# A change to a kernel

A Trainium2 kernel in raw Bass. Each change is traced through the code before it is run; then its result is given, and at the end why.

## The inputs

From the reference program:

~~~python
D_MODEL = 1024
BATCH = 1
SEQ = 256
DEPTH = 2
CHUNK = 64
Q_BLOCK = 128
HEAD_DIM = 64
A_HEADS = 8
A_KV_HEADS = 2
A_WINDOW = 128
A_WINDOW_CHUNKS = A_WINDOW // CHUNK
B_HEADS = 8
FORGET_BIAS_INIT = 2.0
C_HEADS = D_MODEL // (2 * HEAD_DIM)
A_Q = A_HEADS * HEAD_DIM
A_KV = A_KV_HEADS * HEAD_DIM
B_W = B_HEADS * HEAD_DIM
EVEN_IN = A_Q + 2 * A_KV + 3 * B_W + B_HEADS
EVEN_MIX = A_Q + B_W
C_QK = 2 * C_HEADS * HEAD_DIM
C_V = C_HEADS * 2 * HEAD_DIM
ODD_IN = 2 * C_QK + C_V
D_FF = 2816
N_EXPERTS = 8
TOP_K = 2
D_FF_EXPERT = 3584
MOE_BLOCK = 256
N_EVEN = (DEPTH + 1) // 2
N_ODD = DEPTH // 2
ALPHA = (2.0 * DEPTH) ** 0.25
BETA = (8.0 * DEPTH) ** -0.25
LN_EPS = 1e-5
RMS_EPS = 1e-5
NEG_INF = -1e30
kernel_name = "hybrid_swa_fox_diffattn_moe_deepnorm"
_drawn_inputs = setup_inputs
def setup_inputs(seed: int = 0) -> dict:
    key = jax.random.key(seed)
    ks = iter(jax.random.split(key, 32))
    def nrm(shape, scale):
        return scale * jax.random.normal(next(ks), shape, jnp.float32)
    D = D_MODEL
    return {
        "x": nrm((BATCH, SEQ, D), 1.0),
        "e_w_in": nrm((N_EVEN, D, EVEN_IN), D ** -0.5),
        "e_b_forget": FORGET_BIAS_INIT + nrm((N_EVEN, B_HEADS), 0.1),
        "e_sinks": nrm((N_EVEN, A_HEADS), 0.5),
        "e_w_out": nrm((N_EVEN, EVEN_MIX, D), BETA * EVEN_MIX ** -0.5),
        "e_ln1_g": 1.0 + nrm((N_EVEN, D), 0.02),
        "e_ln1_b": nrm((N_EVEN, D), 0.02),
        "e_w_gate": nrm((N_EVEN, D, D_FF), D ** -0.5),
        "e_w_up": nrm((N_EVEN, D, D_FF), D ** -0.5),
        "e_w_down": nrm((N_EVEN, D_FF, D), BETA * D_FF ** -0.5),
        "e_ln2_g": 1.0 + nrm((N_EVEN, D), 0.02),
        "e_ln2_b": nrm((N_EVEN, D), 0.02),
        "o_w_in": nrm((N_ODD, D, ODD_IN), D ** -0.5),
        "o_lambda_q1": nrm((N_ODD, HEAD_DIM), 0.1),
        "o_lambda_k1": nrm((N_ODD, HEAD_DIM), 0.1),
        "o_lambda_q2": nrm((N_ODD, HEAD_DIM), 0.1),
        "o_lambda_k2": nrm((N_ODD, HEAD_DIM), 0.1),
        "o_subln_g": 1.0 + nrm((N_ODD, 2 * HEAD_DIM), 0.02),
        "o_w_out": nrm((N_ODD, C_V, D), BETA * C_V ** -0.5),
        "o_ln1_g": 1.0 + nrm((N_ODD, D), 0.02),
        "o_ln1_b": nrm((N_ODD, D), 0.02),
        "o_w_router": nrm((N_ODD, D, N_EXPERTS), D ** -0.5),
        "o_w_gate": nrm((N_ODD, N_EXPERTS, D, D_FF_EXPERT), D ** -0.5),
        "o_w_up": nrm((N_ODD, N_EXPERTS, D, D_FF_EXPERT), D ** -0.5),
        "o_w_down": nrm((N_ODD, N_EXPERTS, D_FF_EXPERT, D), BETA * D_FF_EXPERT ** -0.5),
        "o_ln2_g": 1.0 + nrm((N_ODD, D), 0.02),
        "o_ln2_b": nrm((N_ODD, D), 0.02),
    }
def setup_inputs(seed=0):
    import zlib
    import numpy as np
    out = dict(_drawn_inputs(seed))
    spreads = {}
    factors = {'e_b_forget': 64.0,
     'e_sinks': 8.0,
     'o_lambda_q1': 3.264,
     'o_lambda_k1': 5.007,
     'o_lambda_q2': 3.233,
     'o_lambda_k2': 4.407,
     'o_subln_g': 7.521,
     'o_ln2_g': 7.793,
     'o_ln2_b': 7.844}
    for name, (base, spread) in spreads.items():
        noise = np.random.default_rng([zlib.crc32(name.encode()), seed]).standard_normal(out[name].shape)
        drawn = base * np.exp(spread * noise) if base else spread * noise
        out[name] = __import__('jax').numpy.asarray(drawn.astype(out[name].dtype))
    for name, factor in factors.items():
        out[name] = (out[name] * factor).astype(out[name].dtype)
    return out
~~~

## The kernel

This version passes the check below. Parts that the changes do not touch are left out, as marked.

~~~python
from contextlib import ExitStack
import numpy as np
import concourse.bass as bass
from concourse import mybir
ALU = mybir.AluOpType
ACT = mybir.ActivationFunctionType
AX_X = mybir.AxisListType.X
F32 = mybir.dt.float32
F32R = mybir.dt.float32r
I32 = mybir.dt.int32
P = 128
D = 1024
TOK = 256
TB = TOK // P
KT = D // P
CHUNK = 64
DH = 64
# ... lines 18 to 20 left out
N_EXP = 8
D_FFE = 3584
# ... lines 23 to 25 left out
BIG = 3.0e38
UNIT = 2048
FC = D_FF // 256
EC = D_FFE // 512
U_IN_E, U_OUT, U_FFN, U_IN_O = 10, 4, 3 * FC, 12
K_OUT_E = U_IN_E
K_FFN = K_OUT_E + U_OUT
K_IN_O = K_FFN + U_FFN
K_OUT_O = K_IN_O + U_IN_O
N_DENSE = K_OUT_O + U_OUT
PER_EXP = 6 * EC
SPLIT_AHEAD = 3
# ... lines 38 to 40 left out
SLOTS = 14
assert N_DENSE % DENSE_SLOTS == 0 and PER_EXP % SLOTS == 0
assert N_DENSE % SPLIT_AHEAD == 0 and PER_EXP % SPLIT_AHEAD == 0
FFN_ORDER = []
for _c in range(FC):
    FFN_ORDER += [("gate", _c), ("up", _c)] + ([("down", _c - 1)] if _c else [])
FFN_ORDER.append(("down", FC - 1))
EXP_ORDER = []
for _c in range(EC):
    EXP_ORDER += [("gate", _c, 0), ("gate", _c, 1), ("up", _c, 0), ("up", _c, 1)]
# ... lines 51 to 57 stand in the diff
          ("C", 0, 0), ("C", 0, 1), ("C", 1, 0), ("C", 1, 1)]
# ... lines 59 to 65 stand in the diff
        return c
    if what == "down" and c + 1 < FC - 1:
        return c + 1
    return None
# ... lines 70 to 75 left out
def moe_slot(m):
    s = (m + DENSE_SLOTS) % SLOTS
    return s, (N_DENSE // DENSE_SLOTS if s < DENSE_SLOTS else 0) + m // SLOTS + 1
LAST_SLOT = moe_slot(N_MOE - SLOTS)[0]
TAIL_BANKS = (7, 4, 0, 2)
def trunk(nc, x_in, w_dense, w_moe, cst, bias_cst, vec_rows, sinks, b_forget, lam_rows, subln, w_router, out):
    with ExitStack() as ctx:
        def sb(name, shape, dt=F32):
            return ctx.enter_context(nc.sbuf_tensor(name, shape, dt))
        def sem(name):
            return ctx.enter_context(nc.semaphore(name))
        raw = sb("raw", [P, SLOTS * UNIT])
        whi = sb("whi", [P, SPLIT_AHEAD, UNIT], F32R)
        wlo = sb("wlo", [P, SPLIT_AHEAD, UNIT], F32R)
        x = sb("x", [P, TB, D])
        acc = sb("acc", [P, TB, D])
        xth = sb("xth", [P, KT, TOK], F32R)
        xtl = sb("xtl", [P, KT, TOK], F32R)
# ... lines 94 to 103 stand in the diff
        den = sb("den", [P, 2, 8])
        rec = sb("rec", [P, 2, 8])
        snk = sb("snk", [P, 3, 8])
# ... lines 107 to 109 left out
        stats = sb("stats", [P, TB, 6])
        var = sb("var", [P, 2, 8])
        std = sb("std", [P, 2, 8])
        eps = sb("eps", [P, 1])
        lam = sb("lam", [P, 4])
# ... lines 115 to 120 stand in the diff
        ka = extra[:, 1024:1536].rearrange("p (b t) -> p b t", t=TOK)
        qb = extra[:, 1536:2560].rearrange("p (b t) -> p b t", t=TOK)
        kb = extra[:, 2560:3584].rearrange("p (b t) -> p b t", t=TOK)
        ve = extra[:, 3584:4864].rearrange("p (t n) -> p t n", t=TB)
        fz = extra[:, 5376:5520].rearrange("p (i n) -> p i n", n=16)
        qo = extra[:, 0:2048].rearrange("p (b t) -> p b t", t=TOK)
        ko = extra[:, 2048:4096].rearrange("p (b t) -> p b t", t=TOK)
# ... lines 128 to 133 stand in the diff
            if c < FC - 1:
                return hth[:, :], htl[:, :]
            return (t[:, 0:2, :].rearrange("p k n -> p (k n)") for t in (xth, xtl))
        gb_extra = extra[:, 12288:14336].rearrange("p (i n) -> p i n", i=2)
# ... lines 138 to 150 stand in the diff
        tri = con[:, C_TRI:C_TRI + 128]
        ones = con[:, C_TRI + 128:C_TRI + 256]
        iota = con[:, C_IOTA:C_IOTA + 128]
        revidx = con[:, C_REV:C_REV + 8]
        ps = [ctx.enter_context(nc.psum_tensor(f"ps{i}", [P, 512], F32)) for i in range(8)]
        loaded = [sem(f"loaded{i}") for i in range(SLOTS)]
# ... lines 157 to 160 left out
        gb_in = sem("gain_bias_in")
        hi_rdy = sem("hi_ready")
        lo_rdy = sem("lo_ready")
        w_used = sem("w_used")
        src_rdy = sem("src_ready")
# ... lines 166 to 186 left out
        added = sem("norm_input_ready")
        mean_rdy = sem("mean_ready")
        sq_rdy = sem("head_squares_ready")
        var_rdy = sem("head_variances_ready")
        std_rdy = sem("std_ready")
# ... lines 192 to 204 left out
        flag_rdy = sem("flag_ready")
        m_silu = sem("expert_silu")
        m_h = sem("expert_hidden")
# ... lines 208 to 227 stand in the diff
        def prob_banks(g):
            return (0, 1) if g == 3 else (6, 7)
        def tile_of(t, i):
# ... lines 231 to 249 left out
        def as_rows(t, j):
            return unit(t, j).rearrange("p (k n) -> p k n", k=2)
# ... lines 252 to 257 left out
        def _(sp):
            def load(src, s):
                sp.dma_start(raw[:, s * UNIT:(s + 1) * UNIT], src).then_inc(loaded[s], 16)
            for tb in range(TB):
                sp.dma_start(x[:, tb, :], x_in[0, tb * P:(tb + 1) * P, :]).then_inc(x_here[tb], 16)
            for k in range(N_DENSE):
                if k >= DENSE_SLOTS:
                    sp.wait_ge(lo_rdy, k - DENSE_SLOTS + 1)
                load(w_dense[k], dense_slot(k)[0])
            for m in range(SLOTS):
# ... lines 268 to 274 stand in the diff
            with sp.Fori(0, N_EXP - 1) as e:
                for j in range(PER_EXP):
                    sp.wait_ge(lo_rdy, e * PER_EXP + (N_DENSE + j + 1))
                    load(w_moe[e * PER_EXP + (SLOTS + j)], moe_slot(SLOTS + j)[0])
            for m in range(SLOTS + (N_EXP - 1) * PER_EXP, N_MOE):
                sp.wait_ge(lo_rdy, N_DENSE + m - SLOTS + 1)
                load(w_moe[m], moe_slot(m)[0])
            def store(n):
# ... lines 283 to 293 stand in the diff
                    for j in range(PER_EXP):
                        sp.wait_ge(lo_rdy, e * PER_EXP + (N_DENSE + j + 1))
                        load(w_moe[(e - N_EXP) * PER_EXP + (SLOTS + j)], moe_slot(SLOTS + j)[0])
                for m in range(SLOTS + (N_EXP - 1) * PER_EXP, N_PASS1):
# ... lines 298 to 305 stand in the diff
            pool.dma_start(snk[:, 2, :], b_forget.partition_broadcast(P)).then_inc(small_in, 16)
            pool.dma_start(lam_in, lam_rows[0:3].partition_broadcast(P)).then_inc(small_in, 16)
            pool.dma_start(lam_in2, lam_rows[3].partition_broadcast(P)).then_inc(small_in, 16)
            pool.dma_start(sub_g, subln.partition_broadcast(P)).then_inc(small_in, 16)
            pool.wait_ge(loaded[1], 16)
            pool.dma_start(bias, bias_cst).then_inc(tables_in, 16)
            pool.dma_start(wr_raw, w_router).then_inc(tables_in, 16)
# ... lines 313 to 323 stand in the diff
                pool.nop()
        @block.tensor
        def _(pe):
            mm = pe.matmul
            def three(o, lh, ll, rh, rl, start, stop):
                mm(o, lh, rh, start=start, stop=False)
                mm(o, lh, rl, start=False, stop=False)
                return mm(o, ll, rh, start=False, stop=stop)
            def keep_warm(n, bank, tile=ident):
                for _ in range(n):
                    mm(ps[bank][:, 0:P], tile, tile, start=True, stop=True)
            def turn(t, tiles=range(4)):
                src = acc if t in (1, 4) else x
                for j in tiles:
# ... lines 338 to 341 left out
                    tb, half, bank = tile_of(t, j)
# ... lines 343 to 345 left out
                    elif t == 1:
                        pe.wait_ge(o_ev, 2 * half + tb + 1)
                    else:
                        pe.wait_ge(src_rdy, 2 * (t - 2) + tb + 1)
                    for i in range(4):
                        kt = 4 * half + i
# ... lines 352 to 392 left out
            def scores(g):
                kind, qblk, mp = GROUPS[g]
# ... lines 395 to 508 left out
            def down(c, tb, k):
                h, l = hidden(c)
                mix(k, tb, c == 0, c == FC - 1,
                    lambda r2, tb: h[:, r2 * TOK + tb * P:r2 * TOK + (tb + 1) * P],
                    lambda r2, tb: l[:, r2 * TOK + tb * P:r2 * TOK + (tb + 1) * P])
# ... lines 514 to 520 left out
            for i, (what, c) in enumerate(FFN_ORDER):
# ... lines 522 to 535 left out
                else:
# ... lines 537 to 539 left out
                    r.then_inc(w_used, 1)
# ... lines 541 to 561 left out
            mm(ps[1][0:1, 16:24], ones[:, 0:1], chosen[:, 1, :], start=False, stop=True).then_inc(pos_ps, 1)
            keep_warm(WARM_ROUTE[1], 5)
            def gather(n):
                pe.wait_ge(oh_rdy, n + 1)
                for kt in range(KT):
                    bank = ps[1 if kt < 4 else 3]
                    for tb in range(TB):
# ... lines 569 to 594 stand in the diff
                    if c == 0:
                        pe.wait_ge(sc_acc, e * 4 + 4)
# ... lines 597 to 602 stand in the diff
                    pe.wait_ge(lo_rdy, e * PER_EXP + (N_DENSE + j + 1))
# ... lines 604 to 620 stand in the diff
                        for i in range(4):
                            kt = 4 * half + i
                            r = three(bank[:, :], xth[:, kt, 0:P], xtl[:, kt, 0:P], h[:, i, :], l[:, i, :],
                                      kt == 0, kt == KT - 1)
                    r.then_inc(w_used, 1)
# ... lines 626 to 628 left out
                        scatter(e, 1)
                    if j == 5:
                        pe.wait_ge(sc_acc, e * 4 + 3)
# ... lines 632 to 658 stand in the diff
        def _(act):
            A = act.activation
            def hi(wait, used, j, slot):
                act.wait_ge(loaded[slot], wait)
                if used is not None:
                    act.wait_ge(w_used, used)
                A(unit(whi, j), raw[:, slot * UNIT:(slot + 1) * UNIT], ACT.Copy).then_inc(hi_rdy, 1)
# ... lines 666 to 671 left out
            def turned(t, tiles=range(4)):
                for i in tiles:
                    tb, half, bank = tile_of(t, i)
                    act.wait_ge(xt_ps, 4 * t + i + 1)
                    A(xth[:, 4 * half:4 * half + 4, tb * P:(tb + 1) * P],
                      ps[bank][:, :].rearrange("p (k n) -> p k n", k=4), ACT.Copy).then_inc(xth_rdy, 1)
            chained = [0]
            def link(r):
                chained[0] += 1
                r.then_inc(act_self, 1)
                act.wait_ge(act_self, chained[0])
            def root(i, v, n):
                A(std[:, i, 0:v.shape[1]], v, ACT.Sqrt, bias=eps[:, 0:1], scale=1.0 / n).then_inc(std_rdy, 1)
# ... lines 685 to 694 stand in the diff
                link(A(st[:, 2:3], st[:, 1:2], ACT.Copy, scale=-1.0 / D))
                A(st[:, 3:4], st[:, 0:1], ACT.Identity, bias=st[:, 2:3], scale=-1.0 / D).then_inc(mean_rdy, 1)
            def norm_root(n, tb):
                st = stats[:, tb, :]
                act.wait_ge(mean_rdy, 2 * n + tb + 1)
                link(A(spare[:, 1024:2048], acc[:, tb, :], ACT.Square, bias=st[:, 3:4], accum_out=st[:, 4:5]))
                root(tb, st[:, 4:5], D)
# ... lines 702 to 709 left out
            def exps(g):
                act.wait_ge(neg_rdy, g + 1)
                nk = P * (GROUPS[g][1] + 1)
                for h in range(8):
                    A(S[g % 2][:, h, 0:nk], S[g % 2][:, h, 0:nk], ACT.Exp, bias=negm[:, g % 2, h:h + 1],
                      accum_out=sm[:, g % 4, h:h + 1]).then_inc(e_rdy, 1)
# ... lines 716 to 758 left out
            def evac_odd(i):
# ... lines 760 to 763 left out
                else:
                    blk = 4 * (i // 4) + 2 * (i % 2)
                    if i % 4 < 2:
                        for s in range(2):
                            r = A(qo[:, blk + s, :], b[:, s, :], ACT.Copy,
                                  scale=con[:, C_QS + (blk + s) % 4:C_QS + (blk + s) % 4 + 1])
# ... lines 770 to 779 left out
            for k in range(N_DENSE):
# ... lines 781 to 786 left out
                if K_FFN <= k < K_IN_O:
                    what, c = FFN_ORDER[k - K_FFN]
# ... lines 789 to 808 left out
                if k == 1:
# ... lines 810 to 812 left out
                    A(fz[:, 2, :], fz[:, 2, :], ACT.Exp, scale=-1.0).then_inc(fg_s, 1)
                    act.wait_ge(fg_v, 2)
                    A(fz[:, 4, :], fz[:, 3, :], ACT.Ln).then_inc(fg_s, 1)
                if k == 3:
                    act.wait_ge(tables_in, 2 * 16)
                    A(wrh[:, :, :], wr_raw, ACT.Copy).then_inc(wr_h, 1)
                if k == U_IN_E - 1:
                    even_end()
                if k == K_OUT_O - 1:
                    A(stats[:, 0, 5:6], eps[:, 0:1], ACT.Sqrt)
                    for tb in range(TB):
                        act.wait_ge(o_ps, VALUE_ORDER.index(5 + 2 * tb) + 1)
                        for h, o in enumerate(heads_in_psum(tb)):
                            r = A(spare[:, (8 * tb + h) * P:(8 * tb + h + 1) * P], o, ACT.Square,
                                  accum_out=var[:, tb, h:h + 1])
                        r.then_inc(sq_rdy, 1)
                        act.wait_ge(var_rdy, tb + 1)
                        root(tb, var[:, tb, :], P)
                        turned(4, (2 * tb, 2 * tb + 1))
# ... lines 832 to 881 stand in the diff
                    s, n = moe_slot(N_MOE + j)
                    hi(16 * n, N_DENSE + N_MOE + j - SPLIT_AHEAD + 1, j, s)
                A(r1[3], r1[3], ACT.Silu)
# ... lines 885 to 893 stand in the diff
        def _(dve):
            chained = [0]
            def link(r):
                chained[0] += 1
                r.then_inc(dve_self, 1)
                dve.wait_ge(dve_self, chained[0])
            def lo(count, j, slot):
                dve.wait_ge(hi_rdy, count)
                dve.tensor_tensor(unit(wlo, j), raw[:, slot * UNIT:(slot + 1) * UNIT],
                                  unit(whi, j).bitcast(F32), ALU.subtract).then_inc(lo_rdy, 1)
# ... lines 904 to 908 left out
            def turned(t, tiles=range(4)):
                for i in tiles:
                    tb, half, bank = tile_of(t, i)
                    part = (slice(None), slice(4 * half, 4 * half + 4), slice(tb * P, (tb + 1) * P))
                    dve.wait_ge(xth_rdy, 4 * t + i + 1)
                    dve.tensor_tensor(xtl[part], ps[bank][:, :].rearrange("p (k n) -> p k n", k=4),
                                      xth[part].bitcast(F32), ALU.subtract).then_inc(xtl_rdy, 1)
            def score_max(g):
                kind, qblk, _ = GROUPS[g]
# ... lines 918 to 921 left out
                for i, h in enumerate(SCORE_ORDER):
                    dve.wait_ge(s_ps, 4 * g + i // 2 + 1)
                    bank, c0 = score_at(h)
                    dve.tensor_tensor_reduce(
# ... lines 926 to 928 left out
                        scale=1.0 if kind == "B" else slope(h), scalar=-BIG,
                        op0=ALU.subtract if kind == "B" else ALU.add, op1=ALU.max,
                        accum_out=mx[:, g % 2, h:h + 1]).then_inc(s_max, 1)
# ... lines 932 to 938 left out
            def head_out(g):
                kind, qblk, _ = GROUPS[g]
# ... lines 941 to 997 left out
            def norm_sum(k, n, tb):
                if tb == 0:
                    dve.wait_ge(sum_rdy, n + 1)
                else:
                    dve.wait_ge(w_used, k + 1)
                for h in range(2):
                    c = slice(h * 512, h * 512 + 512)
                    dve.scalar_tensor_tensor(out=acc[:, tb, c], in0=x[:, tb, c], scalar=ALPHA,
                                             in1=yb(tb, h)[:, :], op0=ALU.mult, op1=ALU.add).then_inc(added, 1)
            def norm_end(n, tb, roots, gb):
# ... lines 1008 to 1019 stand in the diff
                norm_end(n, 0, roots, gb_extra)
                norm_sum(k, n, 1)
                norm_end(n, 1, roots, gb_extra)
# ... lines 1023 to 1031 left out
            for k in range(N_DENSE):
# ... lines 1033 to 1038 left out
                if K_FFN <= k < K_IN_O:
                    what, c = FFN_ORDER[k - K_FFN]
                    if what == "up":
                        dve.wait_ge(f_silu, c + 1)
                        dve.tensor_tensor(htmp[:, :], htmp[:, :], ps[2 + c % 2][:, :], ALU.mult).then_inc(f_h, 1)
                    n = hidden_after(what, c)
                    if n is not None:
                        h, l = hidden(n)
                        dve.wait_ge(f_hi, n + 1)
                        dve.tensor_tensor(l, htmp[:, :], h.bitcast(F32), ALU.subtract).then_inc(f_lo, 1)
# ... lines 1049 to 1119 left out
            dve.tensor_copy(lgt[:, :], ps[0][0:8, 0:TOK]).then_inc(lgt_rdy, 1)
# ... lines 1121 to 1126 left out
            dve.tensor_tensor(chosen, oh1, oh2, ALU.add).then_inc(sel_rdy, 1)
# ... lines 1128 to 1139 left out
            link(dve.tensor_scalar(posm[:, :, 0:8], pos, -1.0, None, ALU.add))
            link(dve.tensor_scalar(posm[:, :, 8:16], pos, -1.0 - P, None, ALU.add))
            link(dve.tensor_reduce(r1[4][0:1, 0:1], ps[1][0:1, 16:24], AX_X, ALU.max))
# ... lines 1143 to 1148 stand in the diff
                r.then_inc(oh_rdy, 1)
            def gathered(n):
                dve.wait_ge(ga_hi, n + 1)
# ... lines 1152 to 1156 left out
            def scattered(n, tb):
                for nn in range(2):
                    i = 2 * tb + nn
                    o = acc[:, tb, nn * 512:(nn + 1) * 512]
                    dve.wait_ge(sc_ps, n * 4 + (i + 1))
# ... lines 1162 to 1205 stand in the diff
            with dve.If(more > 0):
# ... lines 1207 to 1218 stand in the diff
def constants():
    c = np.zeros((P, C_END), np.float32)
    c[:, C_ID:C_ID + P] = np.eye(P)
    c[:, C_TRI:C_TRI + P] = np.triu(np.ones((P, P)))
    c[:, C_TRI + P:C_TRI + 2 * P] = 1.0
    for b in range(4):
        for r in range(2):
# ... lines 1226 to 1231 stand in the diff
    b = np.zeros((P, B_END), np.float32)
    for at, valid in ok.items():
        full = np.where(valid, 0.0 if at == B_B else near, -1e30 if at == B_B else -1e34)
# ... lines 1235 to 1243 left out
def dense_stream(e_w_in, e_w_out, e_w_gate, e_w_up, e_w_down, o_w_in, o_w_out):
# ... lines 1245 to 1251 left out
    gate, up, down = col_units(e_w_gate), col_units(e_w_up), row_units(e_w_down)
    part = {"gate": gate, "up": up, "down": down}
    ffn = np.stack([part[what][c] for what, c in FFN_ORDER])
    return np.concatenate([col_units(np.concatenate(cols, axis=1)), row_units(e_w_out), ffn,
                           col_units(o_w_in)[[0, 1, 4, 5, 2, 3, 6, 7, 8, 9, 10, 11]], row_units(o_w_out)])
# ... lines 1257 to 1259 left out
        for j, (what, c, half) in enumerate(EXP_ORDER):
# ... lines 1261 to 1297 left out
~~~

## The check

Each version is built for the chip and then run in the instruction-level simulator with its race detector on. The run must end, and the outputs must be finite and agree with the reference within bounds. A version can fail by a data race, a semaphore race, a deadlock, NaN or inf, wrong values, a read of memory that it has not written, or a refusal by the build. The simulator fills memory that was never written with NaN and refuses most reads of bytes that still belong to an earlier tile.

## Change 1, to the kernel above

~~~diff
--- before.py
+++ after.py
@@ -51,7 +51,7 @@
     if _c:
         EXP_ORDER += [("down", _c - 1, 0), ("down", _c - 1, 1)]
 EXP_ORDER += [("down", EC - 1, 0), ("down", EC - 1, 1)]
-C_ID, C_TRI, C_QS, C_IOTA, C_REV, C_END = 0, 128, 384, 388, 516, 524
+C_ID, C_TRI, C_QS, C_IOTA, C_REV, C_TOK, C_END = 0, 128, 384, 388, 516, 524, 526
 BIAS_W = 384
 B_A, B_B, B_C, B_END = 0, 384, 768, 1152
 GROUPS = [("A", 0, 0), ("A", 1, 0), ("B", 0, 0), ("B", 1, 0),
@@ -59,7 +59,7 @@
 TR_BEFORE = [0]
 for _kind, _qblk, _map in GROUPS:
     TR_BEFORE.append(TR_BEFORE[-1] + (2 * (_qblk + 1) if _kind != "C" or _map == 1 else 0))
-WARM_START, WARM_FIRST, WARM_NORM, WARM_HEADS, WARM_TAIL = 9, 26, 16, 8, 4
+WARM_START, WARM_FIRST, WARM_NORM, WARM_HEADS = 9, 26, 16, 8
 WARM_ROUTE = (12, 16, 10)
 def hidden_after(what, c):
     if what == "up" and c in (0, FC - 1):
@@ -94,10 +94,11 @@
         hth = sb("hth", [P, 512], F32R)
         htl = sb("htl", [P, 512], F32R)
         htmp = sb("htmp", [P, 512])
-        work = sb("work", [P, 1536])
+        work = sb("work", [P, 1280])
         con = sb("con", [P, C_END])
         wrh = sb("wrh", [P, KT, N_EXP], F32R)
         wrl = sb("wrl", [P, KT, N_EXP], F32R)
+        ohot_t = sb("ohot_t", [P, TOK], F32R)
         mx = sb("mx", [P, 2, 8])
         negm = sb("negm", [P, 2, 8])
         sm = sb("sm", [P, 4, 8])
@@ -115,6 +116,8 @@
         posm = sb("posm", [P, TB, 17])
         gates = sb("gates", [P, TB, 17])
         flag = sb("flag", [1, 1], I32)
+        slot_tok = sb("slot_tok", [P, 1], I32)
+        x_rows = nc.dram_tensor("x_rows", (TOK, D), F32, kind="Internal").ap()
         lgt = biasb[0:8, 0, 0:TOK]
         extra = raw[:, DENSE_SLOTS * UNIT:]
         qa = extra[:, 0:1024].rearrange("p (b t) -> p b t", t=TOK)
@@ -128,6 +131,7 @@
         vo = extra[:, 4096:6144].rearrange("p (t n) -> p t n", t=TB)
         S = [extra[:, 6144 + 2048 * i:8192 + 2048 * i].rearrange("p (h n) -> p h n", h=8) for i in range(2)]
         spare = biasb[:, :, :].rearrange("p h n -> p (h n)")
+        xg = spare[:, 2048:3072]
         PT2 = [extra[:, 10240 + 2048 * i:12288 + 2048 * i].rearrange("p (k n) -> p k n", k=2) for i in range(2)]
         PT = 2 * PT2 + [None, PT2[0], None, PT2[1]]
         def hidden(c):
@@ -138,13 +142,23 @@
         gb_last = raw[:, LAST_SLOT * UNIT:(LAST_SLOT + 1) * UNIT].rearrange("p (i n) -> p i n", i=2)
         xo = raw[:, (LAST_SLOT + 1) * UNIT:(LAST_SLOT + 2) * UNIT].rearrange("p (t n) -> p t n", t=TB)
         bias = work[:, 0:B_END]
-        wr_raw = work[:, B_END:B_END + 64].rearrange("p (k n) -> p k n", n=8)
-        sub_g = work[:, B_END + 64:B_END + 192]
-        lam_in = work[:, B_END + 192:B_END + 384].rearrange("p (i n) -> p i n", n=DH)
+        wr_raw = extra[:, 5712:5776].rearrange("p (k n) -> p k n", n=8)
+        sub_g = work[:, B_END:B_END + 128]
+        lam_in = extra[:, 5520:5712].rearrange("p (i n) -> p i n", n=DH)
         lam_in2 = biasb[:, 0, 0:DH]
-        y = work[:, 0:1024]
         ohot = work[:, 1024:1280].rearrange("p (t s) -> p t s", t=TB)
-        ohot_t = work[:, 1280:1536]
+        def out_half(t, nn):
+            return t[:, 4 * nn:4 * nn + 4, P:TOK]
+        def expert_hidden(c, f):
+            if c < EC - 1:
+                return hth[:, f * P:(f + 1) * P], htl[:, f * P:(f + 1) * P]
+            return xth[:, f, P:TOK], xtl[:, f, P:TOK]
+        def expert_hidden_all(c):
+            if c < EC - 1:
+                return [t[:, :].rearrange("p (k n) -> p k n", k=4) for t in (hth, htl)]
+            return [t[:, 0:4, P:TOK] for t in (xth, xtl)]
+        def out_bank(nn):
+            return ps[5 + nn][:, :].rearrange("p (k n) -> p k n", k=4)
         rt = [htmp[:, 16 * i:16 * i + 16].rearrange("p (t n) -> p t n", t=TB) for i in range(16)]
         r1 = [htmp[:, 256 + 2 * i:258 + 2 * i] for i in range(8)]
         ident = con[:, C_ID:C_ID + 128]
@@ -208,20 +222,25 @@
         m_tr = sem("expert_hidden_t_in_psum")
         m_hi = sem("expert_hidden_hi")
         m_lo = sem("expert_hidden_lo")
+        xr_out = sem("x_rows_written")
+        ix_ps = sem("slot_tokens_in_psum")
+        ix_rdy = sem("slot_tokens_ready")
+        ga_in = sem("gathered_rows_in")
         ga_ps = sem("gathered_in_psum")
         ga_hi = sem("gathered_hi")
         ga_lo = sem("gathered_lo")
         oh_rdy = sem("onehot_ready")
         oht_ps = sem("onehot_t_in_psum")
         oht_rdy = sem("onehot_t_ready")
-        ye_rdy = sem("expert_out_ready")
+        ye_rdy = sem("expert_out_hi_ready")
+        yl_rdy = sem("expert_out_lo_ready")
         sc_ps = sem("scattered_in_psum")
         sc_acc = sem("scattered_added")
         dve_self = sem("vector_chain")
         act_self = sem("scalar_chain")
         stored = sem("stored")
         y_half = sem("last_expert_out_first_half_in_psum")
-        yh_rdy = sem("last_expert_out_first_half_ready")
+        y_first = sem("last_expert_out_first_half_ready")
         tail_ps = sem("last_scattered_in_psum")
         tail_acc = sem("last_scattered_added")
         OUT_BANKS = [(0,), (1,), (2,), (3,), None, (0, 1), None, (2, 3)]
@@ -268,7 +287,9 @@
                 if m < DENSE_SLOTS - 1:
                     sp.wait_ge(o_ps, 6)
                 elif m == DENSE_SLOTS - 1:
-                    sp.wait_ge(src_rdy, 8)
+                    for tb in range(TB):
+                        sp.wait_ge(src_rdy, 7 + tb)
+                        sp.dma_start(x_rows[tb * P:(tb + 1) * P, :], x[:, tb, :]).then_inc(xr_out, 16)
                 else:
                     sp.wait_ge(lo_rdy, N_DENSE + m - 2 * DENSE_SLOTS + 1)
                 load(w_moe[m], moe_slot(m)[0])
@@ -283,11 +304,11 @@
                 for tb in range(TB):
                     sp.wait_ge(src_rdy, 9 + 2 * n + tb)
                     sp.dma_start(out[0, tb * P:(tb + 1) * P, :], xo[:, tb, :]).then_inc(stored, 16)
-                sp.wait_ge(stored, 32 * (n + 1))
-            store(0)
             sp.wait_ge(flag_rdy, 1)
             more = sp.value_load(flag[0:1, 0:1], min_val=0, max_val=1)
+            store(0)
             with sp.If(more > 0):
+                sp.wait_ge(stored, 32)
                 for m in range(SLOTS):
                     load(w_moe[m], moe_slot(m)[0])
                 with sp.Fori(N_EXP, 2 * N_EXP - 1) as e:
@@ -298,8 +319,9 @@
                     sp.wait_ge(lo_rdy, N_DENSE + N_MOE + m - SLOTS + 1)
                     load(w_moe[m], moe_slot(m)[0])
                 store(1)
+                sp.wait_ge(stored, 64)
             with sp.Else():
-                sp.nop()
+                sp.wait_ge(stored, 32)
         @block.gpsimd
         def _(pool):
             pool.dma_start(snk[:, 0, :], sinks.partition_broadcast(P)).then_inc(small_in, 16)
@@ -313,11 +335,22 @@
             for n, (s, v) in enumerate(((o_ev, 4), (src_rdy, 2), (o_ps, 6))):
                 pool.wait_ge(s, v)
                 pool.dma_start(gb_extra, vec_rows[n].partition_broadcast(P)).then_inc(gb_in, 16)
+            def gather_rows(n):
+                pool.wait_ge(ix_rdy, n)
+                pool.wait_ge(ga_ps, n)
+                pool.indirect_dma_start(out=xg, out_offset=None, in_=x_rows[:, :],
+                                        in_offset=bass.IndirectOffsetOnAxis(ap=slot_tok[:, 0:1], axis=0),
+                                        bounds_check=TOK - 1, oob_is_err=False).then_inc(ga_in, 16)
+            pool.wait_ge(xr_out, 32)
+            for n in range(1, N_EXP):
+                gather_rows(n)
             pool.wait_ge(lo_rdy, N_DENSE + N_MOE - SLOTS + 1)
             pool.dma_start(gb_last, vec_rows[3].partition_broadcast(P)).then_inc(gb_in, 16)
             pool.wait_ge(flag_rdy, 1)
             more = pool.value_load(flag[0:1, 0:1], min_val=0, max_val=1)
             with pool.If(more > 0):
+                for n in range(N_EXP, 2 * N_EXP + 1):
+                    gather_rows(n)
                 pool.wait_ge(lo_rdy, N_DENSE + N_MOE + N_PASS1)
                 pool.dma_start(gb_last, vec_rows[3].partition_broadcast(P)).then_inc(gb_in, 16)
             with pool.Else():
@@ -569,26 +602,48 @@
                         r = mm(bank[:, (kt % 4) * P:(kt % 4) * P + P], x[:, tb, kt * P:(kt + 1) * P],
                                ohot[:, tb, :], start=tb == 0, stop=tb == TB - 1)
                 r.then_inc(ga_ps, 1)
+            def find_rows(n):
+                pe.wait_ge(oh_rdy, n + 1)
+                pe.wait_ge(oht_rdy, n + 1)
+                for tb in range(TB):
+                    r = mm(ps[7][:, 256:257], ohot[:, tb, :], con[:, C_TOK + tb:C_TOK + tb + 1],
+                           start=tb == 0, stop=tb == TB - 1)
+                r.then_inc(ix_ps, 1)
+            def turn_rows(n):
+                pe.wait_ge(ga_in, n * 16)
+                for kt in range(KT):
+                    bank = ps[1 if kt < 4 else 3]
+                    r = pe.transpose(bank[:, (kt % 4) * P:(kt % 4) * P + P], xg[:, kt * P:(kt + 1) * P], ident)
+                r.then_inc(ga_ps, 1)
             def scatter(n, tb):
                 if tb == 0:
-                    pe.wait_ge(ye_rdy, n + 1)
+                    pe.wait_ge(yl_rdy, n + 1)
                     pe.wait_ge(oht_rdy, n + 1)
                 for nn in range(2):
                     i = 2 * tb + nn
                     if tb == 1:
                         pe.wait_ge(sc_acc, n * 4 + (i - 1))
-                    mm(ps[7 if i % 2 == 0 else 4][:, :], ohot_t[:, tb * P:(tb + 1) * P],
-                       y[:, nn * 512:(nn + 1) * 512], start=True, stop=True).then_inc(sc_ps, 1)
-            def scatter_last(n):
-                pe.wait_ge(oht_rdy, n + 1)
-                for nn in range(2):
-                    if nn == 0:
-                        pe.wait_ge(yh_rdy, n // N_EXP)
+                    bank = ps[7 if i % 2 == 0 else 4]
+                    mm(bank[:, :], ohot_t[:, tb * P:(tb + 1) * P], out_half(xth, nn), start=True, stop=False)
+                    mm(bank[:, :], ohot_t[:, tb * P:(tb + 1) * P], out_half(xtl, nn),
+                       start=False, stop=True).then_inc(sc_ps, 1)
+            def scatter_last(n, nn):
+                if nn == 0:
+                    pe.wait_ge(oht_rdy, n + 1)
+                    if n == N_EXP:
+                        pe.wait_ge(y_first, 1)
                     else:
-                        pe.wait_ge(ye_rdy, n + 1)
-                    for tb in range(TB):
-                        mm(ps[TAIL_BANKS[2 * nn + tb]][:, :], ohot_t[:, tb * P:(tb + 1) * P],
-                           y[:, nn * 512:(nn + 1) * 512], start=True, stop=True).then_inc(tail_ps, 1)
+                        pe.wait_ge(yl_rdy, n + 1)
+                else:
+                    pe.wait_ge(ye_rdy, 2 * n + 1)
+                for tb in range(TB):
+                    mm(ps[TAIL_BANKS[2 * nn + tb]][:, :], ohot_t[:, tb * P:(tb + 1) * P], out_half(xth, nn),
+                       start=True, stop=False)
+                if nn == 1:
+                    pe.wait_ge(yl_rdy, n + 1)
+                for tb in range(TB):
+                    mm(ps[TAIL_BANKS[2 * nn + tb]][:, :], ohot_t[:, tb * P:(tb + 1) * P], out_half(xtl, nn),
+                       start=False, stop=True).then_inc(tail_ps, 1)
             def expert(e, last=False):
                 def hidden_t(c):
                     pe.wait_ge(m_h, e * EC + (c + 1))
@@ -597,6 +652,11 @@
                     for i in range(4):
                         r = pe.transpose(ps[4][:, i * P:(i + 1) * P], htmp[:, i * P:(i + 1) * P], ident)
                     r.then_inc(m_tr, 1)
+                def down(c, half, j, r2, n):
+                    hh, hl = expert_hidden(c, 2 * half + r2)
+                    cc = slice(n * 512, n * 512 + 512)
+                    return three(ps[5 + n][:, :], hh, hl, as_rows(whi, j)[:, r2, cc], as_rows(wlo, j)[:, r2, cc],
+                                 c == 0 and half == 0 and r2 == 0, c == EC - 1 and half == 1 and r2 == 1)
                 for j, (what, c, half) in enumerate(EXP_ORDER):
                     if j == 0:
                         pe.wait_ge(ga_lo, e + 1)
@@ -604,17 +664,22 @@
                     if what == "down":
                         if half == 0:
                             pe.wait_ge(m_lo, e * EC + (c + 1))
-                        h, l = as_rows(whi, j), as_rows(wlo, j)
-                        ends = last and j == PER_EXP - 1
-                        for i in range(4):
-                            r2, n = (i % 2, i // 2) if ends else (i // 2, i % 2)
-                            f = slice((2 * half + r2) * P, (2 * half + r2 + 1) * P)
-                            cc = slice(n * 512, n * 512 + 512)
-                            r = three(ps[5 + n][:, :], hth[:, f], htl[:, f], h[:, r2, cc], l[:, r2, cc],
-                                      c == 0 and half == 0 and r2 == 0,
-                                      c == EC - 1 and half == 1 and r2 == 1)
-                            if ends and i == 1:
-                                r.then_inc(y_half, 1)
+                        if last and c == EC - 1:
+                            if half == 1:
+                                for n in range(2):
+                                    down(c, 0, j - 1, 0, n)
+                                    if n == 1:
+                                        scatter_last(N_EXP, 0)
+                                    down(c, 0, j - 1, 1, n)
+                                    down(c, 1, j, 0, n)
+                                    r = down(c, 1, j, 1, n)
+                                    if n == 0:
+                                        r.then_inc(y_half, 1)
+                                r.then_inc(w_used, 2)
+                            continue
+                        for r2 in range(2):
+                            for n in range(2):
+                                r = down(c, half, j, r2, n)
                     else:
                         bank = ps[(0 if what == "gate" else 2) + c % 2]
                         h, l = as_half(whi, j), as_half(wlo, j)
@@ -632,27 +697,30 @@
                         for tb in range(TB):
                             r = pe.transpose(ps[7][:, tb * P:(tb + 1) * P], ohot[:, tb, :], ident)
                         r.then_inc(oht_ps, 1)
+                    if j == 8 and not last:
+                        find_rows(e + 1)
                     if (what, half) == ("gate", 1) and c:
                         hidden_t(c - 1)
-                    if j == PER_EXP - 3:
+                    if j == PER_EXP - 4:
                         hidden_t(EC - 1)
-                        if not last:
-                            gather(e + 1)
+                    if j == PER_EXP - 3 and not last:
+                        turn_rows(e + 1)
             gather(0)
             keep_warm(WARM_ROUTE[2], 5)
             with pe.Fori(0, N_EXP - 1) as e:
                 expert(e)
             expert(N_EXP - 1, True)
-            keep_warm(WARM_TAIL, 1)
-            scatter_last(N_EXP)
+            scatter_last(N_EXP, 1)
             pe.wait_ge(flag_rdy, 1)
             more = pe.value_load(flag[0:1, 0:1], min_val=0, max_val=1)
             with pe.If(more > 0):
                 pe.wait_ge(tail_acc, 4)
-                gather(N_EXP)
+                find_rows(N_EXP)
+                turn_rows(N_EXP)
                 with pe.Fori(N_EXP, 2 * N_EXP) as e:
                     expert(e)
-                scatter_last(2 * N_EXP)
+                scatter_last(2 * N_EXP, 0)
+                scatter_last(2 * N_EXP, 1)
             with pe.Else():
                 pe.nop()
         @block.scalar
@@ -685,10 +753,7 @@
             def norm_mean(n, tb):
                 st = stats[:, tb, :]
                 for h in range(2):
-                    if n >= 3:
-                        act.wait_ge(tail_acc, 4 * (n - 3) + TB * h + tb + 1)
-                    else:
-                        act.wait_ge(added, 4 * n + 2 * tb + h + 1)
+                    act.wait_ge(added, 4 * n + 2 * tb + h + 1)
                     r = A(spare[:, h * 512:(h + 1) * 512], acc[:, tb, h * 512:(h + 1) * 512], ACT.Copy,
                           accum_out=st[:, h:h + 1])
                 link(r)
@@ -832,50 +897,49 @@
             act.wait_ge(top_v, 1)
             A(r1[3], r1[2], ACT.Exp).then_inc(top_s, 1)
             act.wait_ge(flag_rdy, 1)
-            A(y, iota.unsqueeze(1).to_broadcast([P, 8, P]), ACT.Copy, scale=0.0).then_inc(ye_rdy, 1)
-            A(ohot_t, con[:, 0:256], ACT.Copy, scale=0.0).then_inc(oht_rdy, 1)
+            A(xth[:, :, P:TOK], iota.unsqueeze(1).to_broadcast([P, 8, P]), ACT.Copy, scale=0.0).then_inc(ye_rdy, 1)
+            A(ohot_t[:, :], con[:, 0:256], ACT.Copy, scale=0.0).then_inc(oht_rdy, 1)
             def gathered(n):
                 for q in range(2):
                     act.wait_ge(ga_ps, n + 1)
                     r = A(xth[:, 4 * q:4 * q + 4, 0:P], ps[1 + 2 * q][:, :].rearrange("p (k n) -> p k n", k=4), ACT.Copy)
                 r.then_inc(ga_hi, 1)
+            def hidden_hi(e, c):
+                act.wait_ge(m_tr, e * EC + (c + 1))
+                A(expert_hidden_all(c)[0], ps[4][:, :].rearrange("p (k n) -> p k n", k=4), ACT.Copy).then_inc(m_hi, 1)
             def expert(e, last=False):
                 for j, (what, c, half) in enumerate(EXP_ORDER):
                     s, n = moe_slot(j + SPLIT_AHEAD)
-                    if j < PER_EXP - 3 or (j > PER_EXP - 3 and not last):
+                    if j == PER_EXP - 4:
+                        hidden_hi(e, EC - 1)
+                    if j == PER_EXP - 1:
+                        if last:
+                            act.wait_ge(y_half, 1)
+                            A(out_half(xth, 0), out_bank(0), ACT.Copy).then_inc(ye_rdy, 1)
+                        act.wait_ge(w_used, e * PER_EXP + (N_DENSE + j + 1))
+                        for nn in range(1 if last else 0, 2):
+                            A(out_half(xth, nn), out_bank(nn), ACT.Copy).then_inc(ye_rdy, 1)
+                    if j < PER_EXP - 3 or not last:
                         hi(e * (16 * (PER_EXP // SLOTS)) + 16 * n, e * PER_EXP + (N_DENSE + j + 1), j, s)
                     if j == 6:
                         act.wait_ge(oht_ps, e + 1)
-                        A(ohot_t, ps[7][:, 0:256], ACT.Copy).then_inc(oht_rdy, 1)
+                        A(ohot_t[:, :], ps[7][:, 0:256], ACT.Copy).then_inc(oht_rdy, 1)
                     if (what, half) == ("up", 1):
                         act.wait_ge(w_used, e * PER_EXP + (N_DENSE + j + 1))
                         A(htmp[:, :], ps[c % 2][:, :], ACT.Silu).then_inc(m_silu, 1)
-                    if ((what, half) == ("gate", 1) and c) or j == PER_EXP - 3:
-                        act.wait_ge(m_tr, e * EC + (c if j != PER_EXP - 3 else EC))
-                        A(hth[:, :], ps[4][:, :], ACT.Copy).then_inc(m_hi, 1)
+                    if (what, half) == ("gate", 1) and c:
+                        hidden_hi(e, c - 1)
                     if j == PER_EXP - 3 and not last:
-                        hi(e * (16 * (PER_EXP // SLOTS)) + 16 * n, e * PER_EXP + (N_DENSE + j + 1), j, s)
                         gathered(e + 1)
                     if j == PER_EXP - 3 and last:
                         A(stats[:, 1, 5:6], eps[:, 0:1], ACT.Sqrt)
-                    if j == PER_EXP - 1:
-                        if last:
-                            act.wait_ge(y_half, 1)
-                            A(y[:, 0:512], ps[5][:, :], ACT.Copy).then_inc(yh_rdy, 1)
-                        act.wait_ge(w_used, e * PER_EXP + (N_DENSE + j + 1))
-                        for nn in range(1 if last else 0, 2):
-                            r = A(y[:, nn * 512:(nn + 1) * 512], ps[5 + nn][:, :], ACT.Copy)
-                        r.then_inc(ye_rdy, 1)
-            def last_norm(n):
-                for tb in range(TB):
-                    norm_mean(n, tb)
-                    norm_root(n, tb)
             gathered(0)
             A(r1[3], r1[3], ACT.Silu)
             with act.Fori(0, N_EXP - 1) as e:
                 expert(e)
             expert(N_EXP - 1, True)
-            last_norm(3)
+            for tb in range(TB):
+                norm_root(3, tb)
             more = act.value_load(flag[0:1, 0:1], min_val=0, max_val=1)
             with act.If(more > 0):
                 for j in range(SPLIT_AHEAD):
@@ -885,9 +949,9 @@
                 gathered(N_EXP)
                 with act.Fori(N_EXP, 2 * N_EXP) as e:
                     expert(e)
-                act.wait_ge(ye_rdy, 2 * N_EXP + 1)
-                A(stats[:, 1, 5:6], eps[:, 0:1], ACT.Sqrt).then_inc(yh_rdy, 1)
-                last_norm(4)
+                A(stats[:, 1, 5:6], eps[:, 0:1], ACT.Sqrt)
+                for tb in range(TB):
+                    norm_root(4, tb)
             with act.Else():
                 act.nop()
         @block.vector
@@ -1008,12 +1072,11 @@
                 if tb == 0:
                     dve.wait_ge(gb_in, 16 * (n + 1))
                 dve.wait_ge(mean_rdy, 2 * n + tb + 1)
-                xn = x if n < 3 else xo
-                link(dve.scalar_tensor_tensor(out=xn[:, tb, :], in0=acc[:, tb, :], scalar=stats[:, tb, 3:4],
+                link(dve.scalar_tensor_tensor(out=x[:, tb, :], in0=acc[:, tb, :], scalar=stats[:, tb, 3:4],
                                               in1=gb[:, 0, :], op0=ALU.add, op1=ALU.mult))
                 dve.wait_ge(std_rdy, roots + tb + 1)
                 link(dve.reciprocal(std[:, tb, 0:1], std[:, tb, 0:1]))
-                dve.scalar_tensor_tensor(out=xn[:, tb, :], in0=xn[:, tb, :], scalar=std[:, tb, 0:1],
+                dve.scalar_tensor_tensor(out=x[:, tb, :], in0=x[:, tb, :], scalar=std[:, tb, 0:1],
                                          in1=gb[:, 1, :], op0=ALU.mult, op1=ALU.add).then_inc(src_rdy, 1)
             def norm(k, n, roots, t):
                 norm_sum(k, n, 0)
@@ -1143,6 +1206,15 @@
             link(dve.tensor_scalar(r1[4][0:1, 0:1], r1[4][0:1, 0:1], float(P), None, ALU.is_gt))
             dve.tensor_copy(flag[:, :], r1[4][0:1, 0:1]).then_inc(flag_rdy, 1)
             link(dve.tensor_scalar(acc[:, :, :], x[:, :, :], ALPHA, None, ALU.mult))
+            def expert_out_lo(n, last):
+                for nn in range(2):
+                    dve.wait_ge(ye_rdy, 2 * n + (nn + 2))
+                    r = dve.tensor_tensor(out_half(xtl, nn), out_bank(nn), out_half(xth, nn).bitcast(F32), ALU.subtract)
+                    if nn == 1:
+                        r.then_inc(yl_rdy, 1)
+                    elif last:
+                        r.then_inc(y_first, 1)
+                        scattered_last(N_EXP, 0)
             def one_hot(n, e):
                 for tb in range(TB):
                     r = dve.tensor_scalar(ohot[:, tb, :], iota, posm[:, tb, bass.ds(e, 1)], None, ALU.is_equal)
@@ -1162,44 +1234,68 @@
                     dve.scalar_tensor_tensor(out=o, in0=ps[7 if i % 2 == 0 else 4][:, :],
                                              scalar=gates[:, tb, bass.ds(n, 1)], in1=o,
                                              op0=ALU.mult, op1=ALU.add).then_inc(sc_acc, 1)
-            def scattered_last(n):
-                for nn in range(2):
-                    for tb in range(TB):
-                        o = acc[:, tb, nn * 512:(nn + 1) * 512]
-                        dve.wait_ge(tail_ps, 4 * (n // N_EXP - 1) + 2 * nn + tb + 1)
-                        dve.scalar_tensor_tensor(out=o, in0=ps[TAIL_BANKS[2 * nn + tb]][:, :],
-                                                 scalar=gates[:, tb, n:n + 1], in1=o,
-                                                 op0=ALU.mult, op1=ALU.add).then_inc(tail_acc, 1)
+            def scattered_last(n, nn):
+                for tb in range(TB):
+                    o = acc[:, tb, nn * 512:(nn + 1) * 512]
+                    dve.wait_ge(tail_ps, 4 * (n // N_EXP - 1) + 2 * nn + tb + 1)
+                    dve.scalar_tensor_tensor(out=o, in0=ps[TAIL_BANKS[2 * nn + tb]][:, :],
+                                             scalar=gates[:, tb, n:n + 1], in1=o, op0=ALU.mult, op1=ALU.add,
+                                             accum_out=stats[:, tb, nn:nn + 1]).then_inc(tail_acc, 1)
+            def hidden_lo(e, c):
+                dve.wait_ge(m_hi, e * EC + (c + 1))
+                h, l = expert_hidden_all(c)
+                dve.tensor_tensor(l, ps[4][:, :].rearrange("p (k n) -> p k n", k=4), h.bitcast(F32),
+                                  ALU.subtract).then_inc(m_lo, 1)
             def expert(e, last=False):
                 for j, (what, c, half) in enumerate(EXP_ORDER):
-                    if j < PER_EXP - 3 or (j > PER_EXP - 3 and not last):
+                    if j == 1:
+                        scattered(e, 0)
+                    if j == 3:
+                        scattered(e, 1)
+                    if j == PER_EXP - 4:
+                        hidden_lo(e, EC - 1)
+                    if j == PER_EXP - 1:
+                        expert_out_lo(e, last)
+                    if j < PER_EXP - 3 or not last:
                         lo(e * PER_EXP + (N_DENSE + j + SPLIT_AHEAD + 1), j, moe_slot(j + SPLIT_AHEAD)[0])
                     if (what, half) == ("up", 1):
                         dve.wait_ge(m_silu, e * EC + (c + 1))
                         dve.tensor_tensor(htmp[:, :], htmp[:, :], ps[2 + c % 2][:, :], ALU.mult).then_inc(m_h, 1)
-                    if j == 1:
-                        scattered(e, 0)
-                    if j == 3:
-                        scattered(e, 1)
                     if j == 6 and not last:
                         dve.wait_ge(oht_ps, e + 1)
                         one_hot(e + 1, e + 1)
-                    if ((what, half) == ("gate", 1) and c) or j == PER_EXP - 3:
-                        dve.wait_ge(m_hi, e * EC + (c if j != PER_EXP - 3 else EC))
-                        dve.tensor_tensor(htl[:, :], ps[4][:, :], hth[:, :].bitcast(F32), ALU.subtract).then_inc(m_lo, 1)
+                    if j == 9 and not last:
+                        dve.wait_ge(ix_ps, e + 1)
+                        dve.tensor_copy(slot_tok[:, :], ps[7][:, 256:257]).then_inc(ix_rdy, 1)
+                    if (what, half) == ("gate", 1) and c:
+                        hidden_lo(e, c - 1)
                     if j == PER_EXP - 3 and not last:
-                        lo(e * PER_EXP + (N_DENSE + j + SPLIT_AHEAD + 1), j, moe_slot(j + SPLIT_AHEAD)[0])
                         gathered(e + 1)
             one_hot(0, 0)
+            dve.wait_ge(ye_rdy, 1)
+            dve.tensor_scalar(xtl[:, :, P:TOK], iota.unsqueeze(1).to_broadcast([P, 8, P]), 0.0, None,
+                              ALU.mult).then_inc(yl_rdy, 1)
             gathered(0)
             def last_norm(n):
-                dve.wait_ge(tail_acc, 4 * (n - 2))
+                dve.wait_ge(gb_in, 16 * (n + 1))
                 for tb in range(TB):
-                    norm_end(n, tb, 2 * n + 2, gb_last)
+                    dve.wait_ge(tail_acc, 4 * (n - 2) - 1 + tb)
+                    dve.tensor_scalar(stats[:, tb, 3:4], stats[:, tb, 0:1], stats[:, tb, 1:2], -1.0 / D,
+                                      ALU.add, ALU.mult).then_inc(mean_rdy, 1)
+                for tb in range(TB):
+                    dve.wait_ge(mean_rdy, 2 * n + tb + 1)
+                    r = dve.scalar_tensor_tensor(out=xo[:, tb, :], in0=acc[:, tb, :], scalar=stats[:, tb, 3:4],
+                                                 in1=gb_last[:, 0, :], op0=ALU.add, op1=ALU.mult)
+                link(r)
+                for tb in range(TB):
+                    dve.wait_ge(std_rdy, 2 * n + 2 + tb + 1)
+                    link(dve.reciprocal(std[:, tb, 0:1], std[:, tb, 0:1]))
+                    dve.scalar_tensor_tensor(out=xo[:, tb, :], in0=xo[:, tb, :], scalar=std[:, tb, 0:1],
+                                             in1=gb_last[:, 1, :], op0=ALU.mult, op1=ALU.add).then_inc(src_rdy, 1)
             with dve.Fori(0, N_EXP - 1) as e:
                 expert(e)
             expert(N_EXP - 1, True)
-            scattered_last(N_EXP)
+            scattered_last(N_EXP, 1)
             last_norm(3)
             dve.wait_ge(flag_rdy, 1)
             more = dve.value_load(flag[0:1, 0:1], min_val=0, max_val=1)
@@ -1207,12 +1303,15 @@
                 link(dve.memset(gates[:, :, N_EXP:N_EXP + 1], 0.0))
                 dve.wait_ge(oht_ps, N_EXP)
                 one_hot(N_EXP, N_EXP)
+                dve.wait_ge(ix_ps, N_EXP)
+                dve.tensor_copy(slot_tok[:, :], ps[7][:, 256:257]).then_inc(ix_rdy, 1)
                 for j in range(SPLIT_AHEAD):
                     lo(N_DENSE + N_MOE + j + 1, j, moe_slot(N_MOE + j)[0])
                 gathered(N_EXP)
                 with dve.Fori(N_EXP, 2 * N_EXP) as e:
                     expert(e)
-                scattered_last(2 * N_EXP)
+                scattered_last(2 * N_EXP, 0)
+                scattered_last(2 * N_EXP, 1)
                 last_norm(4)
             with dve.Else():
                 dve.nop()
@@ -1226,6 +1325,7 @@
             c[64 * r:64 * r + 64, C_QS + b] = DH ** -0.5 / slope(2 * b + r)
     c[:, C_IOTA:C_IOTA + P] = np.arange(P)
     c[:, C_REV:C_REV + 8] = np.arange(8, 0, -1)
+    c[:, C_TOK:C_TOK + TB] = np.arange(TOK).reshape(TB, P).T
     t, s = np.arange(TOK)[:, None], np.arange(TOK)[None, :]
     near = -np.abs(t - s).astype(np.float32)
     ok = {B_A: (s // CHUNK <= t // CHUNK) & (s // CHUNK >= t // CHUNK - 1), B_B: s <= t, B_C: s // CHUNK <= t // CHUNK}
~~~

### Trace

1. Hunks in order.
 - `C_TOK` adds two columns of token numbers to `con`.
 - `WARM_TAIL` goes.
 - `work` shrinks by 256 columns. `ohot_t` becomes its own F32R buffer of 256 columns.
 - `slot_tok` (I32) and DRAM `x_rows` are new. `xg` is `spare[:, 2048:3072]`.
 - `wr_raw` and `lam_in` move into `extra`; `sub_g` moves inside `work`.
 - `out_half`, `expert_hidden`, `expert_hidden_all` and `out_bank` are new views of `xth`/`xtl` columns 128:256, `hth`/`htl` and banks 5 and 6.
 - Semaphores `xr_out`, `ix_ps`, `ix_rdy`, `ga_in`, `yl_rdy` are new; `yh_rdy` becomes `y_first`.
 - SP stores `x` to `x_rows`. Its store waits move into the branches.
 - Pool gains `gather_rows`.
 - PE gains `find_rows` (bank 7, column 256) and `turn_rows` (banks 1, 3). `scatter`, `scatter_last`, `down` and the order of the last expert change.
 - ACT writes expert output into `xth`, and `hidden_hi` moves to j = PER_EXP-4.
 - DVE gains `expert_out_lo` and `hidden_lo`, sums means through `accum_out`, and `last_norm` is rewritten.
 - `constants` fills `C_TOK`.

2. Sizes: EC = 3584/512 = 7 and PER_EXP = 42. `EXP_ORDER` puts c = 0 at j 0..3. For c = 6, gate/up are j 34..37, the downs of c = 5 are 38 and 39, and the downs of c = 6 are 40 and 41.

3. Space: `work` loses 1024 bytes per partition and `ohot_t` adds 1024. `con` adds 8 and `slot_tok` 4 before padding. Growth is small and other allocations are left out, so no total is formed.

4. Is the row store early? SP waits `src_rdy` at 7 then 8, which the final `turn` also uses through `2 * (t - 2) + tb + 1` with t = 5. Pool waits `xr_out` 32, the full count of both DMAs. The DMA rule of the Trainium skill, that only the full increment means all data landed, is met.

5. Can `slot_tok` be overwritten while the indirect DMA reads it? `gather_rows(1)` waits `ix_rdy` 1 and `ga_ps` 1 (from `gather(0)`). The next write of `slot_tok` waits `ix_ps` 2, raised by `find_rows(2)` in expert 1. PE gets there only after `turn_rows(1)`, which waited `ga_in` 16. `xg` is rewritten only after `ga_ps` 2, raised by that same turn. Closed.

6. Bank 7: `find_rows(e + 1)` waits `oh_rdy` e+2 and `oht_rdy` e+2. `oht_rdy` starts at 1 from the zero fill and rises at each j = 6, so ACT has finished reading columns 0:256. DVE reads column 256 after `ix_ps`. The next scatter into bank 7 waits `yl_rdy` n+1, raised later on DVE's queue. No collision there.

7. Moved inputs: `lam_in` at 5520:5712 and `wr_raw` at 5712:5776 lie past `fz` (5376:5520) and below `S` (6144), but inside `vo` 4096:6144. ACT reads `wr_raw` at k = 3, long before the odd layer. The reader of `lam_in` is left out.

8. Initial fill: `ye_rdy` starts at 1 and gains two per expert. In expert n, `expert_out_lo` waits 2n+2 and 2n+3, so 2 and 3 for n = 0, and 16 and 17 for n = 7. Both halves of `xtl` columns 128:256 are zeroed by DVE before `yl_rdy` 1, so the first scatter has written operands.

9. Aliasing inside `xth`. For c = EC-1, `expert_hidden` returns `xth[:, f, P:TOK]` with f = 0..3. `out_half(xth, 0)` is `t[:, 0:4, P:TOK]`: the same bytes, tiles 0..3, columns 128:256. Does ACT overwrite the last hidden block before PE has consumed it?

10. Ordinary expert: at j = 41 ACT executes `act.wait_ge(w_used, e * PER_EXP + (N_DENSE + j + 1))`, so every down matmul of j 40 and 41 has completed before `out_half(xth, 0)` is written. The previous expert's scatters read `xth` early in the loop, before `m_tr` for c = 6 is raised, so `hidden_hi` at j = 38 is also ordered. Experts 0..6 are safe.

11. Last expert, e = 7. PE skips j = 40 with `continue`, and at j = 41 runs the `for n in range(2)` loop. For n = 0 it issues hidden blocks 0, 1, 2, 3 into bank 5, and the last does `r.then_inc(y_half, 1)`. For n = 1 it issues `down(c, 0, j - 1, 0, 1)`, which reads `xth[:, 0, 128:256]` and `xtl[:, 0, 128:256]` into bank 6, then `scatter_last(N_EXP, 0)`, then hidden blocks 1, 2 and 3.

12. ACT at j = 41 with `last`: `act.wait_ge(y_half, 1)` followed by `A(out_half(xth, 0), out_bank(0), ACT.Copy)`. The wait covers only n = 0. `down(c, 0, j - 1, 0, 1)` follows the increment on PE and reads tile 0, columns 128:256, as its stationary operand, while ACT writes tiles 0..3 of those columns. No semaphore stands between that matmul and the ACT write. The Trainium skill says engines run in parallel and synchronise only through semaphores, so nothing orders this pair.

13. Could another wait close it? ACT's `w_used` wait comes after this write and covers only nn = 1. `ye_rdy` is raised by the write itself. `m_lo` orders creation of the hidden block, not its last read. The pair stays open.

14. The following matmuls are worse placed. `scatter_last(N_EXP, 0)` waits `y_first`, which DVE raises after writing `out_half(xtl, 0)`, itself after ACT's write. So `down(c, 0, j - 1, 1, 1)` and the two after it read expert output in place of hidden blocks 1..3, on every schedule. Bank 6 would then hold wrong sums for output columns 512:1024. These reads are ordered, so they are wrong values; the first matmul of n = 1 is the unordered one. DVE's write of `out_half(xtl, 0)` after `ye_rdy` 16 also races that first matmul's read of `xtl`.

15. Does anything stop the run sooner? The tail chain: PE raises `y_half`, ACT raises `ye_rdy` to 16, DVE raises `y_first`, and PE's `scatter_last` finds `oht_rdy` 9 (1 plus eight experts) and raises `tail_ps` 1 and 2. DVE then adds those and waits `ye_rdy` 17, which follows PE's `w_used` 2. No cycle. Banks 7 and 4 are free by then. Accumulated means pass through `tail_acc` 3 and 4, which cover both halves of each block.

16. New operands: the indirect DMA is issued from GpSimd, `slot_tok` is in SBUF, and PSUM is touched only by PE, ACT and DVE. No printed line gives a refusal.

17. Weighing: the unordered pair, ACT's write of `xth[:, 0:4, P:TOK]` against PE's first n = 1 down, exists on every schedule and precedes any output comparison. The wrong sums of step 14 follow it and would appear only at the comparison. The forecast is a data race, with wrong values second.

Verdict before the run: it fails with a data race (chance of passing: 3 in 100).

### Result

The version failed with a data race.

~~~text
RaceCondition: Single-core race (core 0)
WRITE(xth) without proper synchronization with prior op READ(xth) which is PE instruction #7487, but this WRITE is only synchronized with PE instructions through #7485.
Prior Instruction I-5986 :  PE Matmult out=[dt.float32@ps6_set:[[512, 128], [1, 512]]] in=[dt.float32r@wlo_set+2560:[[6144, 128], [1, 512]], dt.float32r@xth_set+128:[[2048, 128], [1, 128]]] start_tensor_calc=False stop_tensor_calc=False tile_size=(128, 128) tile_position=(0, 0) 
Current Instruction I-7828 : ACT Activation wait:S[last_expert_out_first_half_in_psum]>=1 out=[dt.float32r@xth_set+128:[[2048, 128], [256, 4], [1, 128]]] in=[dt.float32@ps5_set:[[512, 128], [1, 512]], 0, 1, 0] func=ActivationFunctionType.Copy  update:S[expert_out_hi_ready]++1
~~~

## Trying a fix

Step 12 found this pair. ACT's I-7828, waiting only `y_half`, writes four tiles from `xth_set+128`; PE's I-5986 (#7487, synchronized only through #7485) reads tile 0 there for bank 6, `wlo_set+2560`. The block needs tiles that `out_half(..., 0)` does not overwrite, which also mends step 14.

~~~diff
--- before.py
+++ after.py
@@ -153,9 +153,9 @@
             if c < EC - 1:
                 return hth[:, f * P:(f + 1) * P], htl[:, f * P:(f + 1) * P]
-            return xth[:, f, P:TOK], xtl[:, f, P:TOK]
+            return xth[:, 4 + f, P:TOK], xtl[:, 4 + f, P:TOK]
         def expert_hidden_all(c):
             if c < EC - 1:
                 return [t[:, :].rearrange("p (k n) -> p k n", k=4) for t in (hth, htl)]
-            return [t[:, 0:4, P:TOK] for t in (xth, xtl)]
+            return [t[:, 4:8, P:TOK] for t in (xth, xtl)]
         def out_bank(nn):
             return ps[5 + nn][:, :].rearrange("p (k n) -> p k n", k=4)
~~~

The last hidden block then lies in tiles 4..7, which `out_half(..., 1)` overwrites only after `w_used` covers every down; `xtl` follows through `ye_rdy`. Half 0 may fill tiles 0..3 while bank 6 still accumulates. Earlier scatters of tiles 4..7 precede `m_tr` for c = 6. No count or allocation changes. The remaining risk is a fault hidden later, in the new gather, the tail or the second pass; the counts traced there agree. Chance of passing: 84 in 100.

The patched version passed the check.

The run confirms that the moved block clears the race and leaves correct outputs in the simulator; the patched version was not run on a chip. The patch cures the fault, for `xth` and `xtl`, and adds no wait. It keeps the half-way release and gives up no part of the change. That the earlier scatters precede `m_tr` rests partly on left-out lines. The two changed lines were not tested apart.

## Why change 1 failed

The deciding rule comes from the code and the Trainium skill's overview: engines synchronise only through semaphores, so a wait protects only the reads that its increment follows. The original kernel had the same early wait, but `y` lay in `work` and the hidden blocks in `hth`/`htl`. A chip would be harmed: hidden blocks are overwritten before PE reads them.

The trace in hindsight. The cause was reached. Steps 11 and 12 decided it: the order of the n = 1 pass against the `y_half` wait.

Step 14 is false in "the first matmul of n = 1 is the unordered one" and in "first matmul's read of `xtl`": `three` issues three matmuls; the first two read `xth`, the third reads `xtl`. The message names the second.

Step 14's other fault, blocks 1..3 replaced by expert output, follows from the `y_first` wait but was not run separately; the patched version lacks it. Its pass leaves no simulator objection to steps 4 to 8 and 15. In step 10 the scatter position rests partly on left-out lines. Step 7 left the reader of `lam_in` open.

To carry over. When a change moves an output into the buffer that still holds an operand, check that the waits before the write cover, directly or through another engine, the last read of those bytes, above all where a half-way increment starts the write early.
